# A change to a kernel

A Trainium2 kernel in raw Bass. Each change is traced through the code before it is run; then its result is given, and at the end why.

## The inputs

From the reference program:

~~~python
D_MODEL = 1024
BATCH = 1
SEQ = 512
DEPTH = 2
DEC_BATCH = 8
DEC_SEQ = 8
PAST_LEN = 4096
PAGE_SIZE = 128
N_MIXERS = 2
N_A_LAYERS = (DEPTH + 1) // 2
N_B_LAYERS = DEPTH // 2
CHUNK = 128
A_HEADS = 4
A_WIDTH = 3 * D_MODEL
A_HEAD_DIM = A_WIDTH // A_HEADS
CONV_WIDTH = 3
B_WIDTH = D_MODEL
N_GROUPS = 4
EXPERTS_PER_GROUP = 4
N_EXPERTS = N_GROUPS * EXPERTS_PER_GROUP
TOP_K_INNER = 2
D_EXPERT = D_MODEL // 4
PLE_DIM = 256
LN_EPS = 1e-5
DEEPNORM_ALPHA = (2 * DEPTH) ** 0.25
DEEPNORM_BETA = (8 * DEPTH) ** -0.25
kernel_name = "hybrid_chunkgmlp_shortconv_hmoe_step"
_drawn_inputs = setup_inputs
def setup_inputs(seed: int = 0) -> dict:
    key = jax.random.key(seed)
    ks = jax.random.split(key, 32)
    f32 = jnp.float32
    def nrm(k, shape, scale):
        return jax.random.normal(k, shape, f32) * scale
    return {
        "x_prompt": nrm(ks[0], (BATCH, SEQ, D_MODEL), 1.0),
        "x_sample": nrm(ks[1], (DEC_BATCH, DEC_SEQ, D_MODEL), 1.0),
        "state_conv": nrm(ks[2], (N_B_LAYERS, DEC_BATCH, CONV_WIDTH - 1, B_WIDTH), 1.0),
        "p_prompt": nrm(ks[3], (DEPTH, BATCH, SEQ, PLE_DIM), 1.0),
        "p_sample": nrm(ks[4], (DEPTH, DEC_BATCH, DEC_SEQ, PLE_DIM), 1.0),
        "a_w_in": nrm(ks[5], (N_A_LAYERS, D_MODEL, 2 * A_WIDTH), D_MODEL ** -0.5),
        "a_b_in": nrm(ks[6], (N_A_LAYERS, 2 * A_WIDTH), 0.02),
        "a_ln_g": 1.0 + nrm(ks[7], (N_A_LAYERS, A_WIDTH), 0.05),
        "a_ln_b": nrm(ks[8], (N_A_LAYERS, A_WIDTH), 0.02),
        "a_w_s": nrm(ks[9], (N_A_LAYERS, A_HEADS, CHUNK, CHUNK), 0.5 * CHUNK ** -0.5),
        "a_b_s": 1.0 + nrm(ks[10], (N_A_LAYERS, A_HEADS, CHUNK), 0.1),
        "a_w_out": nrm(ks[11], (N_A_LAYERS, A_WIDTH, D_MODEL), DEEPNORM_BETA * A_WIDTH ** -0.5),
        "b_w_in": nrm(ks[12], (N_B_LAYERS, D_MODEL, 3 * B_WIDTH), D_MODEL ** -0.5),
        "b_conv_w": nrm(ks[13], (N_B_LAYERS, CONV_WIDTH, B_WIDTH), CONV_WIDTH ** -0.5),
        "b_w_out": nrm(ks[14], (N_B_LAYERS, B_WIDTH, D_MODEL), DEEPNORM_BETA * B_WIDTH ** -0.5),
        "ln1_g": 1.0 + nrm(ks[15], (DEPTH, D_MODEL), 0.05),
        "ln1_b": nrm(ks[16], (DEPTH, D_MODEL), 0.02),
        "ln2_g": 1.0 + nrm(ks[17], (DEPTH, D_MODEL), 0.05),
        "ln2_b": nrm(ks[18], (DEPTH, D_MODEL), 0.02),
        "moe_w_group": nrm(ks[19], (DEPTH, D_MODEL, N_GROUPS), D_MODEL ** -0.5),
        "moe_b_group": nrm(ks[20], (DEPTH, N_GROUPS), 0.01),
        "moe_w_expert": nrm(ks[21], (DEPTH, D_MODEL, N_EXPERTS), D_MODEL ** -0.5),
        "moe_b_expert": nrm(ks[22], (DEPTH, N_EXPERTS), 0.01),
        "moe_w_gate_up": nrm(ks[23], (DEPTH, N_EXPERTS, D_MODEL, 2 * D_EXPERT), D_MODEL ** -0.5),
        "moe_w_down": nrm(ks[24], (DEPTH, N_EXPERTS, D_EXPERT, D_MODEL), DEEPNORM_BETA * D_EXPERT ** -0.5),
        "ple_w_gate": nrm(ks[25], (DEPTH, D_MODEL, D_MODEL), D_MODEL ** -0.5),
        "ple_b_gate": nrm(ks[26], (DEPTH, D_MODEL), 0.02),
        "ple_w_proj": nrm(ks[27], (DEPTH, PLE_DIM, D_MODEL), DEEPNORM_BETA * PLE_DIM ** -0.5),
    }
def setup_inputs(seed=0):
    import zlib
    import numpy as np
    out = dict(_drawn_inputs(seed))
    spreads = {}
    factors = {'a_ln_b': 2.884, 'moe_b_group': 24.546, 'moe_b_expert': 20.254, 'ple_b_gate': 8.0}
    for name, (base, spread) in spreads.items():
        noise = np.random.default_rng([zlib.crc32(name.encode()), seed]).standard_normal(out[name].shape)
        drawn = base * np.exp(spread * noise) if base else spread * noise
        out[name] = __import__('jax').numpy.asarray(drawn.astype(out[name].dtype))
    for name, factor in factors.items():
        out[name] = (out[name] * factor).astype(out[name].dtype)
    return out
~~~

## The kernel

This version passes the check below. Parts that the changes do not touch are left out, as marked.

~~~python
import concourse.bass as bass
from concourse import mybir
from contextlib import ExitStack
P = 128
D = 1024
KT = D // P
TP, TS = 512, 64
T = TP + TS
NT = 5
HALF = T // 2
AW = 3072
NH = 4
# ... lines 13 to 15 left out
RB, SB = 8, 8
DEPTH = 2
EPS = 1e-5
ALPHA = float((2 * DEPTH) ** 0.25)
UNIT = 2048
# ... lines 21 to 40 left out
M_P = [12 * AR, 0]
M_G = [M_P[0] + 8, 0]
M_CH = M_G[0] + 8
M_B = M_CH + 16
# ... lines 45 to 50 stand in the diff
    def enter(self, it, per):
        self.base, self.it, self.per, self.k = self.base + self.k, it, per, 0
    def leave(self, n):
        assert self.k == self.per, (self.k, self.per)
        self.base, self.k, self.it, self.per = self.base + self.per * n, 0, 0, 0
    def link(self, ins):
        self.k += 1
        ins.then_inc(self.sem, 1)
        self.eng.wait_ge(self.sem, self.base + self.k + (self.it * self.per if self.per else 0))
def trunk(nc, x_in, outs):
# ... lines 61 to 63 left out
    x_prompt = x_in["x_prompt"][0].rearrange("(i p) d -> p i d", p=P)
    x_sample = x_in["x_sample"].rearrange("b s d -> (b s) d")
    w_in = x_in["a_w_in"][0]
    w_out = x_in["a_w_out"][0]
    bw_in = x_in["b_w_in"][0]
    bw_out = x_in["b_w_out"][0]
    v_dram = nc.dram_tensor("v_scratch", (NT, P, AW), f32).ap()
# ... lines 71 to 80 left out
        return nc.alloc_sbuf_tensor_at(name, shape, dt, offset=off)
    def new(name, shape, dt=f32):
# ... lines 83 to 88 left out
    NCOL = 96
    XCOLS = KT * T + 64
# ... lines 91 to 93 left out
    xT = new("xT", [P, XCOLS])
    XH0 = top[0]
    xhi = new("x_hi", [P, XCOLS], f32r)
    xlo = new("x_lo", [P, XCOLS], f32r)
    XH1 = top[0]
    ident = new("ident", [P, P])
    below = new("below", [P, P])
    ones = new("ones", [P, P])
    ones_r = new("ones_r", [P, P], f32r)
# ... lines 103 to 105 left out
    eps = new("eps", [P, 1])
    cols = new("cols", [P, NCOL])
    wst = new("w_spatial", [P, NH, P])
    wss = new("w_spatial_s", [TS, NH, TS])
    bsx = new("b_spatial", [P, NH, P + TS], f32r)
# ... lines 111 to 121 left out
    xtok = at("x_tok", [P, NT, D], f32, S0)
    colsrc = at("cols_src", [NCOL, P], f32, S0 + 20480)
    wsrc = at("w_spatial_src", [P, NH, P], f32, S0 + 20992)
    bsrc = at("b_spatial_src", [1, NH, P], f32, S0 + 23040)
    bss = at("b_spatial_all", [1, NH, P + TS], f32, S0 + 25088)
    bsl = at("b_spatial_low", [1, NH, P + TS], f32r, S0 + 28160)
    vst = at("v_stage", [P, 2, NT, 256], f32, S0)
    bvb = at("v_bias", [P, AW], f32, S0 + 35104)
# ... lines 130 to 201 left out
        return yg3[0:n, k, :] if i % 4 == 3 else yg[0:n, i % 4, k, :]
    ctx = ExitStack()
    with ctx:
        ps = ctx.enter_context(nc.psum_tensor("ps", [P, 8, 512], f32))
# ... lines 206 to 212 stand in the diff
        yg_ld = [sem(f"y_gathered{j}") for j in range(4)]
        ov_ld, ovx_ld = [sem("ovf_w0"), sem("ovf_w1")], [sem("ovf_x0"), sem("ovf_x1")]
# ... lines 215 to 220 stand in the diff
        xT_ok, xhi_ok, xlo_ok = sem("xT_ready"), sem("xhi_ready"), sem("xlo_ready")
        vps_done, vz_done, vg_done, vs_done, v_st = sem("v_product"), sem("v_biased"), sem("v_gelu"), sem("v_stats_done"), [sem("v_stored0"), sem("v_stored1")]
        vn_ok, vstate_st, sg_done, gm_done = sem("v_normed"), sem("v_state_stored"), sem("gate_product"), sem("g_done")
        u_done, gh_done, gl_done = sem("u_done"), sem("g_hi_done"), sem("g_lo_done")
        o_done = sem("out_added")
        pp_done = sem("ple_proj_copied")
        st_ok, sq_ok, rs_ok, nz_ok, ng_ok, nb_ok = sem("stats_ready"), sem("std_ready"), sem("rstd_ready"), sem("normed"), sem("norm_scaled"), sem("norm_done")
        x_st = sem("x_stored")
        p_turn, ph_ok, pl_ok = sem("p_turned"), sem("pT_hi_ready"), sem("pT_lo_ready")
        r_turn, r_cp, r_mm = sem("router_turned"), sem("router_copied"), sem("router_product")
        r_ex, r_ex_ok, m_ok, rank_ok, ab_ok, ab_used, idx_ok = sem("exp_asked"), sem("exp_ready"), sem("onehot_ready"), sem("rank_ready"), sem("slot_onehot_ready"), sem("slot_onehot_used"), sem("idx_ready")
        xs_ok, ym_ok, cb_ok = sem("x_scaled"), sem("first_rows_weighted"), sem("first_rows_added")
        xtp, eth_ok, etl_ok = sem("xg_turned"), sem("xgT_hi_ready"), sem("xgT_lo_ready")
        si_ok, a_ok, at_ok, ath_ok, atl_ok = sem("silu_done"), sem("a_ready"), sem("a_turned"), sem("aT_hi_ready"), sem("aT_lo_ready")
        y_cp, y_st = sem("y_copied"), sem("y_stored")
        ov = [{n: sem(f"ovf_{n}{l}") for n in ("turned", "copied", "gu", "silu", "a", "aturned", "acopied", "y", "ycopied", "stored")} for l in range(DEPTH)]
        sg_ok, pe_ok = sem("gate_ready"), sem("layer_done")
        c_ok, cx_ok = sem("c_copied"), sem("cx_ready")
        past_t, last_ok, last_t, last_cp, cs_st = sem("past_turned"), sem("last_ready"), sem("last_turned"), sem("last_copied"), sem("conv_state_stored")
        out_cp, out_st = sem("rows_copied"), [sem("rows_stored0"), sem("rows_stored1")]
        dch, pch = sem("vector_chain"), sem("pool_chain")
        block = ctx.enter_context(nc.Block())
        def tok(i):
            return P if i < NT - 1 else TS
# ... lines 245 to 254 left out
        def turned_bank(n):
            return 4 + 2 * (n % 2)
# ... lines 257 to 272 left out
        def wait_used(eng, d, it=0, step=0):
# ... lines 274 to 279 left out
            elif d >= 4:
                eng.wait_ge(vps_done, it * (NT * step) + NT * (d - 3))
        TR_IN = 0
# ... lines 283 to 289 stand in the diff
            nc.allow_non_contiguous_dma(reason="rows of weight units")
            def load_unit(d, j, src, n=UNIT, shape=None, it=None, wait=None):
                if wait is not None:
                    sp.wait_ge(split_done, wait)
                sp.dma_start(raw[:, j, 0:n] if shape is None else raw[:, j, 0:n].rearrange("p (k c) -> p k c", c=shape),
                             src).then_inc(wld[j], 16)
            def cols8(w, c0):
# ... lines 297 to 306 stand in the diff
            with sp.Fori(0, AR) as it:
                for j in range(2):
                    load_unit(0, j, cols8(w_in, it * 512 + 256 * j), shape=256, wait=it * 4 + (U_A + j - 3))
                for j in range(2):
                    load_unit(0, 2 + j, rows4(w_out, it * 512, 512 * j), shape=512, wait=it * 4 + (U_A + 2 + j - 3))
            for l in range(DEPTH):
                for j in range(4):
                    load_unit(0, j, x_in["ple_w_proj"][l][:, 256 * j:256 * j + 256].rearrange("(k p) c -> p k c", p=P),
                              n=512, shape=256, wait=U_P[l] + j - 3)
                g_src, d_src = x_in["moe_w_gate_up"][l], x_in["moe_w_down"][l]
                def expert_load(e, src, width, it=None):
                    d = U_E[l] + e
                    sp.wait_ge(split_done, d - 3 if it is None else it * 12 + (d - 3))
                    sp.dma_start(raw[:, e % 4, :].rearrange("p (k c) -> p k c", c=width), src).then_inc(wld[e % 4], 16)
# ... lines 321 to 334 left out
                sp.wait_ge(idx_ok, 3 * (l + 1))
                n = sp.value_load(n_ovf[0:1, 0:1], min_val=0, max_val=OVF)
                with sp.If(n > 0):
                    sp.wait_ge(split_done, U_G[l])
# ... lines 339 to 346 left out
                    with sp.Fori(1, OVF) as i:
                        sp.wait_ge(ov[l]["y"], i)
                        ovf_load(i)
                    sp.wait_ge(ov[l]["y"], OVF)
                for j in range(4):
                    load_unit(0, j, cols8(x_in["ple_w_gate"][l], 256 * j), shape=256, wait=U_G[l] + j - 3)
                if l == 0:
                    with sp.Fori(0, 2) as it:
                        for j in range(4):
                            load_unit(0, j, cols8(bw_in, it * 512 + (D * (1 + j % 2) + 256 * (j // 2))), shape=256,
                                      wait=it * 4 + (U_CH + j - 3))
                    with sp.Fori(0, BR) as it:
                        for j in range(2):
                            load_unit(0, j, cols8(bw_in, it * 512 + 256 * j), shape=256, wait=it * 4 + (U_B + j - 3))
                        for j in range(2):
                            load_unit(0, 2 + j, rows4(bw_out, it * 512, 512 * j), shape=512, wait=it * 4 + (U_B + 2 + j - 3))
            for i in range(NT):
                sp.wait_ge(out_cp, i + 1)
                dst = y_prompt[:, i, :] if i < 4 else y_sample
                sp.dma_start(dst, o_sb[0:tok(i), i % 2, :]).then_inc(out_st[i % 2], 16)
            sp.wait_ge(out_st[0], 48)
            sp.wait_ge(out_st[1], 32)
# ... lines 369 to 374 stand in the diff
            pool.dma_start(colsrc[64:80, :], x_in["ln2_g"].rearrange("l (f p) -> (l f) p", p=P)).then_inc(small_ld, 16)
# ... lines 376 to 405 stand in the diff
                    dst = v_dram[:, :, ds(it * 512 + 256 * j, 256)]
                    pool.dma_start(dst[0:4].rearrange("i p c -> p i c"), vst[:, j, 0:4, :]).then_inc(v_st[j], 16)
                    pool.dma_start(dst[4, 0:TS, :], vst[0:TS, j, 4, :]).then_inc(v_st[j], 16)
            def vrows(r):
                pool.dma_start(vc[:, 0:4, :], v_dram[0:4, :, ds(r * 512, 512)].rearrange("i p c -> p i c")).then_inc(vc_ld, 16)
                pool.dma_start(vc[0:TS, 4, :], v_dram[4, 0:TS, ds(r * 512, 512)]).then_inc(vc_ld, 16)
            def vparams(r):
                for n, name in enumerate(("a_ln_g", "a_ln_b")):
                    pool.dma_start(gb[:, n, :], x_in[name][0:1, ds(r * 512, 512)].to_broadcast([P, 512])).then_inc(vc_ld, 16)
            def vstate(r):
# ... lines 416 to 421 stand in the diff
            with pool.Fori(1, VU // 2) as it:
                v_store(it)
            pool.wait_ge(vz_done, V_DONE)
# ... lines 425 to 437 left out
            for l in range(DEPTH):
                pool.wait_ge(mt_done, M_P[l] - KT)
                for n, g in enumerate((x_in["ln1_g"], x_in["ln1_b"])):
                    pool.dma_start(lnp[:, n, :], g[l:l + 1, :].to_broadcast([P, D])).then_inc(ln_ld, 16)
                pool.dma_start(p_tok[:, 0:4, :], x_in["p_prompt"][l, 0].rearrange("(i p) d -> p i d", p=P)).then_inc(p_ld, 16)
                pool.dma_start(p_tok[0:TS, 4, :], x_in["p_sample"][l].rearrange("b s d -> (b s) d")).then_inc(p_ld, 16)
                pool.dma_start(wr[:, :, 0:4], x_in["moe_w_group"][l].rearrange("(k p) c -> p k c", p=P)).then_inc(wr_ld, 16)
                pool.dma_start(wr[:, :, 4:20], x_in["moe_w_expert"][l].rearrange("(k p) c -> p k c", p=P)).then_inc(wr_ld, 16)
                pool.dma_start(br[:, 0:4], x_in["moe_b_group"][l:l + 1, :].to_broadcast([P, 4])).then_inc(wr_ld, 16)
                pool.dma_start(br[:, 4:20], x_in["moe_b_expert"][l:l + 1, :].to_broadcast([P, 16])).then_inc(wr_ld, 16)
                for i in range(NT):
                    pool.wait_ge(ng_ok, NT * l + i + 1)
                    pool.tensor_tensor(xtok[:, i, :], xtok[:, i, :], lnp[:, 1, :], ALU.add).then_inc(nb_ok, 1)
                    pool.wait_ge(nb_ok, NT * l + i + 1)
                    pool.dma_start(x_dram[l][P * i:P * i + tok(i), :], xtok[0:tok(i), i, :]).then_inc(x_st, 16)
# ... lines 453 to 474 left out
                def norm2(rows):
                    for i in range(NT):
                        if i >= 4:
                            pool.wait_ge(st_ok, 2 * NT * l + NT + i - 3)
                        for k in range(2):
                            pool.indirect_dma_start(out=yrows(i, tok(i), k), out_offset=None, in_=y_dram[l][0:rows, :],
                                                    in_offset=bass.IndirectOffsetOnAxis(ap=pos_u[0:tok(i), i, k:k + 1], axis=0)).then_inc(yg_ld[i % 4], 16)
                    pool.wait_ge(xs_ok, l + 1)
                    for i in range(3, NT):
                        t = tok(i)
                        pool.wait_ge(ym_ok, 2 * l + i - 2)
                        pool.tensor_tensor(xtok[0:t, i, :], xtok[0:t, i, :], yrows(i, t, 0), ALU.add).then_inc(cb_ok, 1)
# ... lines 487 to 490 left out
                if l == 0:
                    pool.wait_ge(pe_ok, KT)
                    pool.dma_start(past[:, :], x_in["state_conv"][0].rearrange("b w d -> (b w) d")).then_inc(past_ld, 16)
# ... lines 494 to 498 left out
        def _(act):
            def hi(d, it=0, step=0):
                j = d % 4
                n = 512 if U_P[0] <= d < U_E[0] or U_P[1] <= d < U_E[1] else UNIT
                assert step % 4 == 0
                act.wait_ge(wld[j], it * (4 * step) + loads_of_slot(d))
                wait_used(act, d, it, step)
# ... lines 506 to 535 stand in the diff
            for n in (VU - 2, VU - 1):
                v_unit(n)
            act.wait_ge(rs_ok, 1)
            act.activation(rstd[:, :], rstd[:, :], ACT.Sqrt).then_inc(sq_ok, 1)
            def a_round(r, it, step, split):
                for fl in range(ROUND):
                    act.wait_ge(gl_done, it * (ROUND * step) + (ROUND * r + fl - 1)) if (r or step or fl >= 2) else None
                    act.wait_ge(mt_done, it * (12 * step) + (M_A + 12 * r + fl + 1))
                    act.wait_ge(cols_ok, 1)
                    act.activation(halves(gf[:, fl % 2, :]), pair(fl % 2), ACT.Gelu,
                                   bias=cols[:, ds(it * (ROUND * step) + (C_BU + ROUND * r + fl), 1)]).then_inc(u_done, 1)
# ... lines 547 to 549 left out
                    act.activation(ghi[:, fl, :], gf[:, fl % 2, :], ACT.Copy).then_inc(gh_done, 1)
# ... lines 551 to 556 left out
            def norm_tile(l, which, i):
                n = 2 * NT * l + NT * which + i
                act.wait_ge(st_ok, n + 1)
                act.activation(rstd[:, i:i + 1], mv[:, i, 1:2], ACT.Sqrt, bias=eps[:, 0:1]).then_inc(sq_ok, 1)
                act.wait_ge(rs_ok, 1 + n + 1)
                if which == 0:
                    b = turned_bank(TR_N1[l] + i)
                    dst, src = xtok[:, i, :].rearrange("p (b t) -> p b t", b=2), ps[:, b:b + 2, :]
                else:
                    dst, src = xtok[:, i, :], xtok[:, i, :]
                act.activation(dst, src, ACT.Identity, bias=nmr[:, i:i + 1], scale=rstd[:, i:i + 1]).then_inc(nz_ok, 1)
            for l in range(DEPTH):
                norm_tile(l, 0, 0)
                norm_tile(l, 0, 1)
                for i in range(NT):
                    act.wait_ge(p_turn, NT * l + i + 1)
                    act.activation(pThi[:, :, P * i:P * i + tok(i)],
                                   ps[:, i % 4, 0:2 * P].rearrange("p (k t) -> p k t", t=P)[:, :, 0:tok(i)], ACT.Copy).then_inc(ph_ok, 1)
# ... lines 575 to 664 left out
                def n2_cols(i):
                    b = turned_bank(TR_N2[l] + i)
                    act.wait_ge(tr_done, TR_N2[l] + i + 1)
                    src = ps[:, b:b + 2, :].rearrange("p b (k t) -> p (b k) t", t=P)[:, :, 0:tok(i)]
# ... lines 669 to 688 left out
                for j in range(4):
                    if U_G[l] + j + AHEAD < U_END:
                        hi(U_G[l] + j + AHEAD)
                    for m in range(2):
# ... lines 693 to 696 left out
                        act.activation(halves(sgm[:, m, :]), pair(m), ACT.Sigmoid,
                                       bias=cols[:, C_BG + KT * l + mo:C_BG + KT * l + mo + 1]).then_inc(sg_ok, 1)
                if l == 0:
                    act.wait_ge(mt_done, M_G[0] + KT)
                    x_hi(pe_ok, KT)
                    for jj in range(4):
                        for m in range(2):
# ... lines 704 to 706 left out
                            act.activation(halves(c_sb[:, m, :]), pair(m), ACT.Copy).then_inc(c_ok, 1)
                        hi(U_CH + 2 * jj + AHEAD)
                        hi(U_CH + 2 * jj + 1 + AHEAD)
                    for r in range(BR):
                        for fl in range(ROUND):
                            q = ROUND * (AR + r) + fl
                            act.wait_ge(gm_done, q + 1)
                            act.activation(ghi[:, fl, :], gf[:, fl % 2, :], ACT.Copy).then_inc(gh_done, 1)
                            hi(U_B + 4 * r + fl + AHEAD)
                        if r == 0:
                            act.wait_ge(last_t, 1)
                            act.activation(last_o[:, :].rearrange("p (b t) -> p b t", b=2), ps[0:18, 6:8, :],
                                           ACT.Copy).then_inc(last_cp, 1)
            for i in range(NT):
                b = turned_bank(TR_OUT + i)
# ... lines 722 to 724 left out
                act.activation(o_sb[:, i % 2, :].rearrange("p (b t) -> p b t", b=2), ps[:, b:b + 2, :],
                               ACT.Copy).then_inc(out_cp, 1)
        @block.vector
        def _(dve):
            ch = Chain(dve, dch)
            def lo(d, it=0, step=0):
                j = d % 4
                n = 512 if U_P[0] <= d < U_E[0] or U_P[1] <= d < U_E[1] else UNIT
# ... lines 733 to 759 stand in the diff
            def v_unit(n, j, it=0, step=0):
                if n >= 2 or step:
                    dve.wait_ge(v_st[j % 2], it * (16 * step) + (n // 2) * 32)
                for i in range(NT):
                    dve.wait_ge(vps_done, it * (NT * step) + (NT * n + i + 1))
                    dve.tensor_tensor(vst[:, j % 2, i, :], ps[:, (NT * n + i) % 4, 0:256],
                                      bvb[:, ds(it * (256 * step) + 256 * n, 256)], ALU.add).then_inc(vz_done, 1)
                    if i == 2 and n + AHEAD >= 4:
                        lo(n + AHEAD, it, step)
                    if i >= 1:
# ... lines 770 to 778 stand in the diff
            for n in (VU - 2, VU - 1):
                v_unit(n, n)
            dve.wait_ge(vs_done, NT * VU)
# ... lines 782 to 784 left out
            dve.tensor_scalar(rstd[:, :], mv[:, :, 1], EPS, None, ALU.add).then_inc(rs_ok, 1)
            dve.wait_ge(sq_ok, 1)
            ch.link(dve.reciprocal(rstd[:, :], rstd[:, :]))
            ch.link(dve.scalar_tensor_tensor(out=nmr[:, :], in0=mv[:, :, 0], scalar=-1.0, in1=rstd[:, :], op0=ALU.mult, op1=ALU.mult))
            def v_norm(i):
                t = tok(i)
                ch.link(dve.tensor_scalar(vc[0:t, i, :], vc[0:t, i, :], rstd[0:t, i:i + 1], nmr[0:t, i:i + 1], ALU.mult, ALU.add))
                ch.link(dve.tensor_tensor(vc[0:t, i, :], vc[0:t, i, :], gb[0:t, 0, :], ALU.mult))
                dve.tensor_tensor(vc[0:t, i, :], vc[0:t, i, :], gb[0:t, 1, :], ALU.add).then_inc(vn_ok, 1)
            def gate_product(r, fl, it, step, split):
# ... lines 795 to 799 left out
                dve.tensor_tensor(gf[:, fl % 2, TP:T], gf[:, fl % 2, TP:T], ps[:, b + 1, 0:TS], ALU.mult).then_inc(gm_done, 1)
# ... lines 801 to 803 left out
            def g_low(q, fl):
                dve.wait_ge(gh_done, q + 1)
                dve.tensor_tensor(glo[:, fl, :], gf[:, fl % 2, :], ghi[:, fl, :].bitcast(f32), ALU.subtract).then_inc(gl_done, 1)
            def add_out(m0, o0, mo, it=0, step=0):
# ... lines 808 to 810 left out
                x = halves(xk(xT, mo, 0, T))
                dve.tensor_tensor(x, x, pair(mo % 2), ALU.add).then_inc(o_done, 1)
# ... lines 813 to 822 left out
                            dve.wait_ge(vc_ld, it * (64 * step) + 64 * (r + 2))
                        v_norm(mo - 2)
                    add_out(M_A + 12 * r, KT * r, mo, it, step)
# ... lines 826 to 832 stand in the diff
                a_round(1, it, 1, lambda j: lo(U_A + 4 + j + AHEAD, it, 4))
            ch.leave(AR - 2)
            a_round(AR - 1, 0, 0, lambda j: lo(U_P[0] - 4 + j + AHEAD), norm=False)
            def rstd_of(i, n):
                dve.wait_ge(sq_ok, 1 + n)
                ch.link(dve.reciprocal(rstd[:, i:i + 1], rstd[:, i:i + 1]))
                dve.scalar_tensor_tensor(out=nmr[:, i:i + 1], in0=mv[:, i, 0:1], scalar=-1.0, in1=rstd[:, i:i + 1],
                                         op0=ALU.mult, op1=ALU.mult).then_inc(rs_ok, 1)
            def scale_of(i, n):
                dve.wait_ge(nz_ok, n)
                dve.tensor_tensor(xtok[:, i, :], xtok[:, i, :], lnp[:, 0, :], ALU.mult).then_inc(ng_ok, 1)
            def first_max(src, oh, mx):
                ch.link(dve.tensor_reduce(out=s5[:, mx, :], in_=src, op=ALU.max, axis=AX.X))
                ch.link(dve.tensor_tensor(oh, src, s5[:, mx, :].unsqueeze(2).to_broadcast([P, NT, 4]), ALU.is_equal))
                ch.link(dve.tensor_tensor(oh, oh, minus4, ALU.mult))
                ch.link(dve.tensor_reduce(out=s5[:, 7, :], in_=oh, op=ALU.min, axis=AX.X))
                ch.link(dve.tensor_tensor(oh, minus4, s5[:, 7, :].unsqueeze(2).to_broadcast([P, NT, 4]), ALU.is_equal))
            for l in range(DEPTH):
# ... lines 851 to 988 left out
                with dve.If(n > 0):
                    o = ov[l]
                    with dve.Fori(0, OVF) as i:
                        dve.wait_ge(o["silu"], i + 1)
                        dve.tensor_tensor(act_a[:, 1, :], act_a[:, 0, :], ps[:, 0, F:2 * F], ALU.mult).then_inc(o["a"], 1)
# ... lines 994 to 997 left out
                for i in range(NT + 1):
                    if i < NT:
# ... lines 1000 to 1003 left out
                        for k in range(0 if i < 3 else 1, 2):
                            ch.link(dve.scalar_tensor_tensor(out=xtok[0:t, i, :], in0=yrows(i, t, k), scalar=wtop[0:t, k, i:i + 1],
                                                             in1=xtok[0:t, i, :], op0=ALU.mult, op1=ALU.add))
                        for h in range(2):
                            ins = dve.bn_stats(vstat[:, i, h, :], xtok[:, i, 512 * h:512 * h + 512])
# ... lines 1009 to 1012 left out
                dve.wait_ge(tr_free, TF_N2[l] + NT)
                for k in range(KT):
                    x, c = xk(xT, k, 0, T), KT * l + k
                    dve.tensor_scalar(x, x, cols[:, C_G2 + c:C_G2 + c + 1], cols[:, C_B2 + c:C_B2 + c + 1], ALU.mult, ALU.add).then_inc(xT_ok, 1)
                def x_lo(n):
# ... lines 1018 to 1024 stand in the diff
                    for m in range(2):
                        mo = 2 * j + m
                        dve.wait_ge(sg_ok, KT * l + mo + 1)
# ... lines 1028 to 1035 stand in the diff
                    for m in range(2):
                        ins = dve.memset(cx[:, m, 0:2], 0.0)
                    ch.link(ins)
                    def conv_tile(f, m):
                        own = cx[:, m, 2 + TP:].rearrange("p (b t) -> p b t", t=2 + SB)
                        dve.tensor_copy(own[:, :, 0:2], pastT[:, f, :].rearrange("p (b w) -> p b w", w=2))
                        for h, (c0, c1) in enumerate(((0, HALF), (HALF, TP))):
                            dve.tensor_tensor(cx[:, m, 2 + c0:2 + c1], c_sb[:, m, c0:c1], ps[:, 2 * m + h, c0 - HALF * h:c1 - HALF * h], ALU.mult)
                        dve.tensor_tensor(own[:, :, 2:], c_sb[:, m, TP:T].rearrange("p (b t) -> p b t", t=SB),
                                          ps[:, 2 * m + 1, TP - HALF:HALF].rearrange("p (b t) -> p b t", t=SB), ALU.mult).then_inc(cx_ok, 1)
                        dve.wait_ge(cx_ok, f + 1)
                        o_p, o_s = conv[:, f, 0:TP], conv[:, f, TP:T].rearrange("p (b t) -> p b t", t=SB)
                        w = [cols[:, C_CW + KT * n + f:C_CW + KT * n + f + 1] for n in range(3)]
                        dve.tensor_scalar(o_p, cx[:, m, 0:TP], w[0], None, ALU.mult)
                        ch.link(dve.tensor_scalar(o_s, own[:, :, 0:SB], w[0], None, ALU.mult))
                        for n in (1, 2):
                            dve.scalar_tensor_tensor(out=o_p, in0=cx[:, m, n:n + TP], scalar=w[n], in1=o_p, op0=ALU.mult, op1=ALU.add)
                            ch.link(dve.scalar_tensor_tensor(out=o_s, in0=own[:, :, n:n + SB], scalar=w[n], in1=o_s, op0=ALU.mult, op1=ALU.add))
                        dve.tensor_copy(last[:, f, 0:2], cx[:, m, TP:TP + 2])
                        dve.tensor_copy(last[:, f, 2:].rearrange("p (b w) -> p b w", w=2), own[:, :, SB:SB + 2]).then_inc(last_ok, 1)
# ... lines 1056 to 1062 left out
                    for r in range(BR):
                        for fl in range(ROUND):
                            q = ROUND * (AR + r) + fl
                            dve.wait_ge(mt_done, M_B + 12 * r + fl + 1)
                            dve.tensor_tensor(halves(gf[:, fl % 2, :]), halves(conv[:, ROUND * r + fl, :]), pair(fl % 2), ALU.mult).then_inc(gm_done, 1)
# ... lines 1068 to 1075 left out
        def _(pe):
# ... lines 1077 to 1102 left out
            def first_tile(x0):
                for k in range(KT):
                    pe.wait_ge(xlo_ok, x0 + k + 1)
                    ins = dense_tile(0, 0, 0, KT, w8, xhi, xlo, xview, k, k + 1)
# ... lines 1107 to 1142 stand in the diff
                    v_unit(4 + j, j, it, 4)
            pe.wait_ge(vz_done, V_DONE)
            pe.wait_ge(bsl_ld, 16)
            pe.wait_ge(ones_ok, 1)
            pe.wait_ge(blk_ld, 16 * RB)
# ... lines 1148 to 1164 left out
            def a_round(r, it, step):
                def u_tile(fl):
# ... lines 1167 to 1172 left out
                    dense_tile(fl % 2, fl // 2, P * (fl % 2), KT, w8, xhi, xlo, xview).then_inc(mt_done, 1)
# ... lines 1174 to 1200 left out
            for l in range(DEPTH):
# ... lines 1202 to 1358 left out
                for i in range(NT):
                    if i >= 2:
                        pe.wait_ge(tr_free, TF_N2[l] + i - 1)
                    pe.wait_ge(nz_ok, 2 * NT * l + NT + i + 1)
                    turn_rows(TR_N2[l] + i, xtok[:, i, :])
                pe.wait_ge(atl_ok, NE * (l + 1))
                for mo in range(KT):
                    if mo % 2 == 0:
                        pe.wait_ge(split_done, U_G[l] + mo // 2 + 1)
                    if mo >= 2:
                        pe.wait_ge(sg_ok, KT * l + mo - 1)
# ... lines 1370 to 1376 stand in the diff
                        ins = pe.transpose(ps[:, 6, 2 * RB * k:2 * RB * k + 2 * RB], past[:, k * P:k * P + P], ident[0:2 * RB, 0:2 * RB])
                    ins.then_inc(past_t, 1)
                    for jj in range(4):
                        for part in range(2):
                            pe.wait_ge(split_done, U_CH + 2 * jj + part + 1)
                            for m in range(2):
# ... lines 1383 to 1385 left out
                                    pe.wait_ge(cx_ok, 2 * jj - 1 + m)
                                else:
                                    pe.wait_ge(sg_ok, KT)
# ... lines 1389 to 1395 stand in the diff
                                pe.wait_ge(split_done, U_B + 4 * r + fl // 2 + 1)
                            if fl >= 2:
                                pe.wait_ge(gm_done, ROUND * (AR + r) + fl - 1)
# ... lines 1399 to 1402 left out
                            dense_tile(fl % 2, fl // 2, P * (fl % 2), KT, w8, xhi, xlo, xview).then_inc(mt_done, 1)
                        out_tiles(ROUND * (AR + r + 1), gm_done, ROUND * (AR + r + 1), KT * (AR + r), U_B + 4 * r + 2)
                        if r == 0:
                            pe.wait_ge(last_ok, KT)
                            for k in range(KT):
                                ins = pe.transpose(ps[0:18, 6 + k // 4, (k % 4) * P:(k % 4) * P + P], last[:, k, :], ident[:, :])
# ... lines 1409 to 1423 left out
    arrays, ins, outs = {}, {}, []
# ... lines 1425 to 1427 left out
        ins[name] = nc.dram_tensor(f"in_{name}", a.shape, _mybir.dt.from_np(a.dtype), kind="ExternalInput").ap()
    for i, (shape, dtype) in enumerate(_OUTS):
# ... lines 1430 to 1433 left out
~~~

## The check

Each version is built for the chip and then run in the instruction-level simulator with its race detector on. The run must end, and the outputs must be finite and agree with the reference within bounds. A version can fail by a data race, a semaphore race, a deadlock, NaN or inf, wrong values, a read of memory that it has not written, or a refusal by the build. The simulator fills memory that was never written with NaN and refuses most reads of bytes that still belong to an earlier tile. The race detector takes semaphore waits and drains, with what follows from them, as order. Queue order serves between TensorE's matmuls and transposes, except in the row-tile case below; on another engine it does not order a compute instruction's write after an earlier compute instruction's read, whatever the distance. It also counts as data races, when nothing orders them, two engines on one PSUM bank and 32-partition quadrant, reads included; two matmuls from different row tiles of one tiling mode into one bank and quadrant; and two Pool instructions in which different Q7 cores both read or both write the same 16 partitions, the cores being counted from each operand's start partition. A wait on an engine's compute instruction covers its earlier compute instructions. Most reads of SBUF or PSUM bytes last written under another tensor's name are refused, padding included.

## Change 1, to the kernel above

~~~diff
--- before.py
+++ after.py
@@ -45,6 +45,7 @@
 M_P[1] = M_B + 12 * BR
 M_G[1] = M_P[1] + 8
 AHEAD = 3
+XB = 2 * NT
 class Chain:
     def __init__(self, eng, sem):
         self.eng, self.sem, self.base, self.k, self.it, self.per = eng, sem, 0, 0, 0, 0
@@ -206,7 +207,8 @@
         def sem(name):
             return ctx.enter_context(nc.semaphore(name))
         wld = [sem(f"w_loaded{j}") for j in range(4)]
-        x_ld, small_ld, ws_ld, bv_ld = sem("x_loaded"), sem("small_loaded"), sem("ws_loaded"), sem("v_bias_loaded")
+        x_ld = [sem(f"x_loaded{i}") for i in range(NT)]
+        small_ld, ws_ld, bv_ld = sem("small_loaded"), sem("ws_loaded"), sem("v_bias_loaded")
         blk_ld, bsl_ld = sem("blocks_loaded"), sem("bias_low_loaded")
         vc_ld, ln_ld, p_ld, wr_ld, past_ld = sem("v_cols_loaded"), sem("ln_loaded"), sem("p_loaded"), sem("router_loaded"), sem("past_loaded")
         xg_ld = [sem("x_gathered0"), sem("x_gathered1")]
@@ -215,6 +217,7 @@
         hi_done, split_done = sem("w_hi_done"), sem("w_split_done")
         eu_used = sem("expert_unit_used")
         mt_done = sem("pair_done")
+        ident_ok, xs_sum, xs_scaled = sem("ident_ready"), sem("x_summed"), sem("x_alpha_ready")
         const_ok, cols_ok, ws_t, ws_cp, ws_ok = sem("consts_ready"), sem("cols_ready"), sem("ws_turned"), sem("ws_copied"), sem("ws_ready")
         bs_ok, bsh_ok, bsl_ok, ones_ok = sem("bias_spread"), sem("bias_high"), sem("bias_low"), sem("ones_ready")
         tr_done, tr_free = sem("turned"), sem("turned_free")
@@ -283,7 +286,7 @@
         TR_N1 = [NT, NT * 3]
         TR_N2 = [NT * 2, NT * 4]
         TR_OUT = NT * 5
-        TF_N2 = [NT, NT * 2]
+        TF_N2 = [0, NT]
         V_DONE = NT * VU
         @block.sync
         def _(sp):
@@ -297,10 +300,14 @@
                 return w[:, ds(c0, 256)].rearrange("(k p) c -> p k c", p=P)
             def rows4(w, r0, c0):
                 return w[ds(r0, 512), c0:c0 + 512].rearrange("(k p) c -> p k c", p=P)
-            sp.dma_start(xtok[:, 0:4, :], x_prompt).then_inc(x_ld, 16)
-            sp.dma_start(xtok[0:TS, 4, :], x_sample).then_inc(x_ld, 16)
-            for j in range(4):
-                load_unit(j, j, cols8(w_in, AW + 256 * j), shape=256)
+            def load_x(i):
+                src = x_prompt[:, i, :] if i < NT - 1 else x_sample
+                sp.dma_start(xtok[0:tok(i), i, :], src).then_inc(x_ld[i], 16)
+            for i in range(NT):
+                load_x(i)
+                if i in (0, 2, 4):
+                    load_unit(i // 2, i // 2, cols8(w_in, AW + 256 * (i // 2)), shape=256)
+            load_unit(3, 3, cols8(w_in, AW + 256 * 3), shape=256)
             with sp.Fori(1, VU // 4) as it:
                 for j in range(4):
                     load_unit(0, j, cols8(w_in, it * 1024 + (AW + 256 * j)), shape=256, wait=it * 4 + (U_V + j - 3))
@@ -369,6 +376,16 @@
         @block.gpsimd
         def _(pool):
             ch = Chain(pool, pch)
+            pool.memset(ones[:, :], 1.0)
+            ch.link(pool.memset(ident[:, :], 0.0))
+            pool.affine_select(out=ident[:, :], in_=ident[:, :], compare_op=ALU.not_equal, fill=1.0, base=0,
+                               pattern=[[-1, P]], channel_multiplier=1).then_inc(ident_ok, 1)
+            pool.dma_start(bvb[:, :], x_in["a_b_in"][0:1, AW:2 * AW].to_broadcast([P, AW])).then_inc(bv_ld, 16)
+            pool.memset(xhi[:, KT * T:].bitcast(f32), 0.0)
+            pool.memset(xlo[:, KT * T:].bitcast(f32), 0.0)
+            ch.link(pool.memset(xT[:, KT * T:], 0.0))
+            pool.memset(xtok[TS:P, 4, :], 0.0).then_inc(ident_ok, 1)
+            pool.wait_ge(ident_ok, 2)
             pool.dma_start(colsrc[0:24, :], x_in["a_b_in"][0, 0:AW].rearrange("(f p) -> f p", p=P)).then_inc(small_ld, 16)
             pool.dma_start(colsrc[24:40, :], x_in["ple_b_gate"].rearrange("l (f p) -> (l f) p", p=P)).then_inc(small_ld, 16)
             pool.dma_start(colsrc[40:64, :], x_in["b_conv_w"][0].rearrange("w (f p) -> (w f) p", p=P)).then_inc(small_ld, 16)
@@ -376,30 +393,15 @@
             pool.dma_start(colsrc[80:96, :], x_in["ln2_b"].rearrange("l (f p) -> (l f) p", p=P)).then_inc(small_ld, 16)
             pool.dma_start(wsrc[:, :, :], x_in["a_w_s"][0].rearrange("h t s -> t h s")).then_inc(ws_ld, 16)
             pool.dma_start(bsrc[:, :, :], x_in["a_b_s"]).then_inc(ws_ld, 16)
-            pool.dma_start(bvb[:, :], x_in["a_b_in"][0:1, AW:2 * AW].to_broadcast([P, AW])).then_inc(bv_ld, 16)
-            ch.link(pool.memset(ident[:, :], 0.0))
-            pool.memset(ones[:, :], 1.0)
             pool.memset(below[:, :], 1.0)
-            pool.memset(eps[:, :], EPS)
-            ch.link(pool.memset(xT[:, KT * T:], 0.0))
-            ch.link(pool.memset(xtok[TS:P, 4, :], 0.0))
+            ch.link(pool.memset(eps[:, :], EPS))
             ch.link(pool.memset(wss[:, :, :], 0.0))
-            pool.affine_select(out=ident[:, :], in_=ident[:, :], compare_op=ALU.not_equal, fill=1.0, base=0,
-                               pattern=[[-1, P]], channel_multiplier=1)
             pool.affine_select(out=below[:, :], in_=below[:, :], compare_op=ALU.is_gt, fill=0.0, base=0,
                                pattern=[[1, P]], channel_multiplier=-1)
             pool.iota(iota[:, :], pattern=[[1, P]], base=0, channel_multiplier=0, allow_small_or_imprecise_dtypes=True)
             pool.iota(iota_e[:, :], pattern=[[P, NE]], base=0, channel_multiplier=0, allow_small_or_imprecise_dtypes=True)
             ch.link(pool.iota(tokid[:, :], pattern=[[P, NT]], base=0, channel_multiplier=1, allow_small_or_imprecise_dtypes=True))
             pool.memset(tokid[TS:P, 4:5], 0.0).then_inc(const_ok, 1)
-            pool.wait_ge(ws_cp, 1)
-            pool.affine_select(out=wst[:, :, :], in_=wst[:, :, :], compare_op=ALU.is_ge, fill=0.0, base=0,
-                               pattern=[[0, NH], [1, P]], channel_multiplier=-1).then_inc(ws_ok, 1)
-            pool.wait_ge(ws_ok, 1)
-            for b in range(RB):
-                pool.dma_start(wss[SB * b:SB * b + SB, :, SB * b:SB * b + SB], wst[0:SB, :, 0:SB]).then_inc(blk_ld, 16)
-            pool.wait_ge(bsl_ok, 1)
-            pool.dma_start(bsx[1:2, :, :], bsl[:, :, :]).then_inc(bsl_ld, 16)
             def v_store(it):
                 for j in range(2):
                     pool.wait_ge(vg_done, it * (2 * NT) + NT * (j + 1))
@@ -416,6 +418,15 @@
                 pool.dma_start(v_state_p[:, ds(r * 512, 512)], vc[:, 3, :]).then_inc(vstate_st, 16)
                 pool.dma_start(v_state_s[:, ds(r * 512, 512)], vc[0:TS, 4, :]).then_inc(vstate_st, 16)
             v_store(0)
+            pool.wait_ge(ws_cp, 1)
+            pool.affine_select(out=wst[:, :, :], in_=wst[:, :, :], compare_op=ALU.is_ge, fill=0.0, base=0,
+                               pattern=[[0, NH], [1, P]], channel_multiplier=-1).then_inc(ws_ok, 1)
+            pool.wait_ge(ws_ok, 1)
+            for b in range(RB):
+                pool.dma_start(wss[SB * b:SB * b + SB, :, SB * b:SB * b + SB], wst[0:SB, :, 0:SB]).then_inc(blk_ld, 16)
+            pool.wait_ge(bsl_ok, 1)
+            pool.dma_start(bsx[1:2, :, :], bsl[:, :, :]).then_inc(bsl_ld, 16)
+            pool.wait_ge(bsl_ld, 16)
             pool.wait_ge(v_st[0], 32)
             pool.wait_ge(v_st[1], 32)
             vrows(0)
@@ -506,30 +517,28 @@
                 act.activation(whi[:, j, 0:n], raw[:, j, 0:n], ACT.Copy).then_inc(hi_done, 1)
             for i in range(NT):
                 act.wait_ge(tr_done, TR_IN + i + 1)
-                b = turned_bank(TR_IN + i)
-                src = ps[:, b:b + 2, :].rearrange("p b (k t) -> p (b k) t", t=P)[:, :, 0:tok(i)]
-                dst = xT[:, 0:KT * T].rearrange("p (k t) -> p k t", t=T)[:, :, P * i:P * i + tok(i)]
-                act.activation(dst, src, ACT.Copy).then_inc(tr_free, 1)
-                act.wait_ge(tr_free, TR_IN + i + 1)
-                act.activation(xhi[:, 0:KT * T].rearrange("p (k t) -> p k t", t=T)[:, :, P * i:P * i + tok(i)], dst,
-                               ACT.Copy).then_inc(xhi_ok, 1)
-                if i == 1:
+                for b in range(2):
+                    src = ps[:, turned_bank(TR_IN + i) + b, :].rearrange("p (k t) -> p k t", t=P)[:, :, 0:tok(i)]
+                    dst = xhi[:, 0:KT * T].rearrange("p (k t) -> p k t", t=T)[:, 4 * b:4 * b + 4, P * i:P * i + tok(i)]
+                    act.activation(dst, src, ACT.Copy).then_inc(xhi_ok, 1)
+                if i == 0:
                     hi(0)
-            act.activation(xhi[:, KT * T:], xT[:, KT * T:], ACT.Copy).then_inc(xhi_ok, 1)
             for d in range(1, 4):
                 hi(d)
-            act.wait_ge(bs_ok, 1)
-            act.activation(bsx[0:1, :, :], bss[:, :, :], ACT.Copy).then_inc(bsh_ok, 1)
-            act.wait_ge(const_ok, 1)
-            act.activation(ones_r[:, :], ones[:, :], ACT.Copy).then_inc(ones_ok, 1)
             def v_unit(n, it=0, step=0):
                 for i in range(NT):
                     act.wait_ge(vz_done, it * (NT * step) + (NT * n + i + 1))
                     act.activation(vst[:, n % 2, i, :], vst[:, n % 2, i, :], ACT.Gelu).then_inc(vg_done, 1)
                     if i == 1 and n + AHEAD >= 4:
                         hi(n + AHEAD, it, step)
-            for n in range(2):
-                v_unit(n)
+            v_unit(0)
+            act.wait_ge(xs_sum, 4)
+            act.activation(xT[:, 0:KT * T], xT[:, 0:KT * T], ACT.Copy, scale=ALPHA).then_inc(xs_scaled, 1)
+            act.wait_ge(bs_ok, 1)
+            act.activation(bsx[0:1, :, :], bss[:, :, :], ACT.Copy).then_inc(bsh_ok, 1)
+            act.wait_ge(const_ok, 1)
+            act.activation(ones_r[:, :], ones[:, :], ACT.Copy).then_inc(ones_ok, 1)
+            v_unit(1)
             with act.Fori(0, (VU - 4) // 4) as it:
                 for j in range(4):
                     v_unit(2 + j, it, 4)
@@ -733,27 +742,31 @@
                 dve.wait_ge(hi_done, it * step + (d + 1))
                 dve.tensor_tensor(wlo[:, j, 0:n], raw[:, j, 0:n], whi[:, j, 0:n].bitcast(f32), ALU.subtract).then_inc(split_done, 1)
             for i in range(NT):
-                v = [x[:, 0:KT * T].rearrange("p (k t) -> p k t", t=T)[:, :, P * i:P * i + tok(i)] for x in (xlo, xT, xhi)]
-                dve.wait_ge(xhi_ok, i + 1)
-                dve.tensor_tensor(v[0], v[1], v[2].bitcast(f32), ALU.subtract).then_inc(xlo_ok, 1)
-                if i == 1:
+                for b in range(2):
+                    src = ps[:, turned_bank(TR_IN + i) + b, :].rearrange("p (k t) -> p k t", t=P)[:, :, 0:tok(i)]
+                    h, low = [x[:, 0:KT * T].rearrange("p (k t) -> p k t", t=T)[:, 4 * b:4 * b + 4, P * i:P * i + tok(i)] for x in (xhi, xlo)]
+                    dve.wait_ge(xhi_ok, 2 * i + b + 1)
+                    dve.tensor_tensor(low, src, h.bitcast(f32), ALU.subtract).then_inc(xlo_ok, 1)
+                if i == 0:
                     lo(0)
-                    dve.wait_ge(ws_t, 1)
-                    dve.tensor_copy(cols[:, :], ps[:, 0, 0:NCOL]).then_inc(cols_ok, 1)
-                    dve.tensor_copy(wst[:, :, :], ps[:, 1, :].rearrange("p (h t) -> p h t", h=NH)).then_inc(ws_cp, 1)
-            dve.wait_ge(xhi_ok, NT + 1)
-            dve.tensor_tensor(xlo[:, KT * T:], xT[:, KT * T:], xhi[:, KT * T:].bitcast(f32), ALU.subtract).then_inc(xlo_ok, 1)
             for d in range(1, 4):
                 lo(d)
-            dve.wait_ge(ws_ld, 32)
-            dve.memset(bsx[:, :, :].bitcast(f32), 0.0)
-            dve.tensor_copy(bss[:, :, 0:P], bsrc[:, :, :])
-            for h in range(NH):
-                ins = dve.tensor_copy(bss[:, h, P:].rearrange("o (b t) -> o b t", t=SB),
-                                      bsrc[:, h, 0:SB].unsqueeze(1).to_broadcast([1, RB, SB]))
-            ins.then_inc(bs_ok, 1)
-            dve.wait_ge(bsh_ok, 1)
-            dve.tensor_tensor(bsl[:, :, :], bss[:, :, :], bsx[0:1, :, :].bitcast(f32), ALU.subtract).then_inc(bsl_ok, 1)
+            def x_again():
+                dve.wait_ge(xlo_ok, 2 * NT)
+                for c in range(4):
+                    s = slice(c * 2 * T, (c + 1) * 2 * T)
+                    dve.tensor_tensor(xT[:, s], xhi[:, s].bitcast(f32), xlo[:, s].bitcast(f32), ALU.add).then_inc(xs_sum, 1)
+            def small_tables():
+                dve.wait_ge(ws_t, 1)
+                dve.tensor_copy(cols[:, :], ps[:, 4, 0:NCOL]).then_inc(cols_ok, 1)
+                dve.tensor_copy(wst[:, :, :], ps[:, 5, :].rearrange("p (h t) -> p h t", h=NH)).then_inc(ws_cp, 1)
+                dve.memset(bsx[:, :, :].bitcast(f32), 0.0)
+                dve.wait_ge(ws_ld, 32)
+                dve.tensor_copy(bss[:, :, 0:P], bsrc[:, :, :])
+                for h in range(NH):
+                    ins = dve.tensor_copy(bss[:, h, P:].rearrange("o (b t) -> o b t", t=SB),
+                                          bsrc[:, h, 0:SB].unsqueeze(1).to_broadcast([1, RB, SB]))
+                ins.then_inc(bs_ok, 1)
             def v_stats(n, j, it, step, i):
                 dve.wait_ge(vg_done, it * (NT * step) + (NT * n + i + 1))
                 dve.bn_stats(vstat[:, i, ds(it * step + n, 1), :].rearrange("p a b -> p (a b)"), vst[:, j % 2, i, :]).then_inc(vs_done, 1)
@@ -770,9 +783,12 @@
                         v_stats(n, j, it, step, i - 1)
                 v_stats(n, j, it, step, NT - 1)
             dve.wait_ge(bv_ld, 16)
-            dve.wait_ge(bsl_ld, 16)
-            for j in range(2):
-                v_unit(j, j)
+            v_unit(0, 0)
+            x_again()
+            small_tables()
+            v_unit(1, 1)
+            dve.wait_ge(bsh_ok, 1)
+            dve.tensor_tensor(bsl[:, :, :], bss[:, :, :], bsx[0:1, :, :].bitcast(f32), ALU.subtract).then_inc(bsl_ok, 1)
             with dve.Fori(0, (VU - 4) // 4) as it:
                 for j in range(4):
                     v_unit(2 + j, j, it, 4)
@@ -826,7 +842,7 @@
             dve.wait_ge(vc_ld, 64)
             for i in range(NT):
                 v_norm(i)
-            ch.link(dve.tensor_scalar(xT[:, :], xT[:, :], ALPHA, None, ALU.mult))
+            dve.wait_ge(xs_scaled, 1)
             a_round(0, 0, 0, lambda j: lo(U_A + j + AHEAD))
             with dve.Fori(0, AR - 2) as it:
                 ch.enter(it, 2 * NT)
@@ -1018,7 +1034,7 @@
                     for k in range(KT):
                         dve.wait_ge(xhi_ok, n + k + 1)
                         dve.tensor_tensor(xk(xlo, k, 0, T), xk(xT, k, 0, T), xk(xhi, k, 0, T).bitcast(f32), ALU.subtract).then_inc(xlo_ok, 1)
-                x_lo(NT + 1 + 2 * KT * l)
+                x_lo(XB + 2 * KT * l)
                 for j in range(4):
                     if U_G[l] + j + AHEAD < U_END:
                         lo(U_G[l] + j + AHEAD)
@@ -1028,8 +1044,8 @@
                         ch.link(dve.tensor_tensor(sgm[:, m, :], sgm[:, m, :], ppT[:, mo, :], ALU.mult))
                         dve.tensor_tensor(xk(xT, mo, 0, T), xk(xT, mo, 0, T), sgm[:, m, :], ALU.add).then_inc(pe_ok, 1)
                 if l == 0:
-                    x_lo(NT + 1 + KT)
-                    dve.wait_ge(xlo_ok, NT + 1 + 2 * KT)
+                    x_lo(XB + KT)
+                    dve.wait_ge(xlo_ok, XB + 2 * KT)
                     ch.link(dve.tensor_scalar(xT[:, :], xT[:, :], ALPHA, None, ALU.mult))
                     dve.wait_ge(past_t, 1)
                     ch.link(dve.tensor_copy(pastT[:, :, :], ps[:, 6, 0:KT * RB * 2].rearrange("p (k c) -> p k c", k=KT)))
@@ -1107,36 +1123,38 @@
                 ins.then_inc(mt_done, 1)
             def gview(g, k, h):
                 return g[:, k, HALF * h:HALF * h + HALF]
-            pe.wait_ge(const_ok, 1)
-            pe.wait_ge(x_ld, 32)
+            pe.wait_ge(ident_ok, 2)
             def input_turn(i):
+                pe.wait_ge(x_ld[i], 16)
                 if i >= 2:
-                    pe.wait_ge(tr_free, i - 1)
+                    pe.wait_ge(xlo_ok, 2 * (i - 1))
                 turn_rows(TR_IN + i, xtok[:, i, :])
             input_turn(0)
             input_turn(1)
-            pe.wait_ge(small_ld, 80)
-            pe.wait_ge(ws_ld, 32)
-            pe.transpose(ps[:, 0, 0:NCOL], colsrc[:, :], ident[0:NCOL, 0:NCOL])
-            for h in range(NH):
-                ins = pe.transpose(ps[:, 1, h * P:h * P + P], wsrc[:, h, :], ident[:, :])
-            ins.then_inc(ws_t, 1)
+            def small_turns():
+                pe.wait_ge(xlo_ok, 2 * NT)
+                pe.wait_ge(small_ld, 80)
+                pe.wait_ge(ws_ld, 32)
+                pe.transpose(ps[:, 4, 0:NCOL], colsrc[:, :], ident[0:NCOL, 0:NCOL])
+                for h in range(NH):
+                    ins = pe.transpose(ps[:, 5, h * P:h * P + P], wsrc[:, h, :], ident[:, :])
+                ins.then_inc(ws_t, 1)
             def v_unit(n, j, it=0, step=0):
                 pe.wait_ge(split_done, it * step + (n + 1))
                 for i in range(NT):
                     if n == 0:
                         if i + 2 < NT:
                             input_turn(i + 2)
-                        if i < 2:
-                            pe.wait_ge(ws_cp, 1)
-                        pe.wait_ge(xlo_ok, i + 1 if i < NT - 1 else NT + 1)
+                        pe.wait_ge(xlo_ok, 2 * (i + 1))
                     q = NT * n + i
                     if q >= 4 or step:
                         pe.wait_ge(vz_done, it * (NT * step) + (q - 3))
                     products(ps[:, q % 4, 0:256],
                              [(xk(xhi, k, P * i, P), xk(xlo, k, P * i, P), w8(whi, j, k, 0, 256), w8(wlo, j, k, 0, 256))
                               for k in range(KT)]).then_inc(vps_done, 1)
-            for n in range(4):
+            v_unit(0, 0)
+            small_turns()
+            for n in range(1, 4):
                 v_unit(n, n)
             with pe.Fori(0, VU // 4 - 1) as it:
                 for j in range(4):
@@ -1370,7 +1388,7 @@
                     if mo:
                         dense_tile(mo % 2, mo // 2, P * (mo % 2), KT, w8, xhi, xlo, xview).then_inc(mt_done, 1)
                     else:
-                        first_tile(NT + 1 + 2 * KT * l)
+                        first_tile(XB + 2 * KT * l)
                 if l == 0:
                     pe.wait_ge(past_ld, 16)
                     for k in range(KT):
@@ -1389,7 +1407,7 @@
                                 if jj or part or m:
                                     dense_tile(m, (2 * jj + part) % 4, P * m, KT, w8, xhi, xlo, xview).then_inc(mt_done, 1)
                                 else:
-                                    first_tile(NT + 1 + KT)
+                                    first_tile(XB + KT)
                     for r in range(BR):
                         for fl in range(ROUND):
                             if fl % 2 == 0:
~~~

### Trace

1. Hunk by hunk.
 - `XB = 2 * NT` is 10.
 - `x_ld` becomes five semaphores; `ident_ok`, `xs_sum` and `xs_scaled` are new.
 - `TF_N2` goes from [5, 10] to [0, 5].
 - SP loads the rows tile by tile, interleaved with weight units 0 to 3.
 - Pool builds `ident`, `ones`, the three column tails and the `xtok` tail first; `bvb` loads earlier; the `wst`, `wss` and `bsx` work moves behind `v_store(0)`.
 - ACT writes `xhi` from PSUM in halves, drops the `xT` copy and the tail copy, and later scales `xT`.
 - DVE writes `xlo` from PSUM, rebuilds `xT` in `x_again`, and runs `small_tables` after unit 0.
 - DVE loses its ALPHA multiply and waits `xs_scaled`.
 - The `x_lo` and `first_tile` bases become XB-based.
 - PE waits `ident_ok` and `x_ld[i]`, and moves the small transposes to banks 4 and 5.

2. Row loads. `load_x(i)` raises `x_ld[i]` by 16 once, and `input_turn(i)` waits exactly that, so each full count belongs to one DMA. Units 0, 1 and 2 go out at i = 0, 2, 4, and unit 3 afterwards. Slots 0 to 3 are each filled once, as before.

3. Pool start. The `ident` memset is linked before `affine_select`, which raises `ident_ok` to 1. The memsets of the `xhi`, `xlo` and `xT` tails follow, the last one linked. The memset of `xtok[TS:P, 4, :]` raises `ident_ok` to 2. That last one starts at partition 64, so its cores differ from those of its neighbours. Can it race with them? The link on the `xT` tail stands before it and `pool.wait_ge(ident_ok, 2)` after it, so both sides are ordered. The Trainium skill says program order does not hold Q7 cores against each other; these waits do.

4. The other Pool instruction at partition 64 is `pool.memset(tokid[TS:P, 4:5], 0.0).then_inc(const_ok, 1)`. The linked `iota` stands before it. What follows it is no longer `ws_cp` but `v_store(0)`, which waits `vg_done` 10. Values 6 to 10 come from ACT's `v_unit(1)`, behind `act.wait_ge(const_ok, 1)`. The later `affine_select` on `wst` is therefore ordered after the memset.

5. Tails. Product tile 4 reads columns 512 to 639 from each k base: 64 of its own, then 64 of the next k, and for k = 7 the 64 tail columns. All tile columns are present at `xlo_ok` 10. The tails of `xhi` and `xlo` are zeroed by Pool under their own names, and PE passed `ident_ok` 2, which covers the earlier memsets. The f32 bitcast write into an f32r tensor has the same form as the memset of `bsx`, and every operand is SBUF, which Pool may write.

6. PSUM in the input turns. Tile i uses banks 4,5 for even i and 6,7 for odd i. ACT copies half b and raises `xhi_ok` to 2i+b+1; DVE then reads that half while ACT moves to the other bank. Does PE overwrite too soon? `input_turn(2)` waits `xlo_ok` 2, which is both halves of tile 0; `input_turn(4)` waits 6, both halves of tile 2. Each `xlo` write follows its `xhi` copy, so ACT's reads are covered too. DVE's subtract has one PSUM input and one SBUF input, which is legal.

7. Unit 0 progress. PE turns tiles 0 and 1, then waits `split_done` 1. ACT does both halves of tile 0, then `hi(0)`; DVE does both, then `lo(0)`. Neither needs tile 2 for that, so PE continues. Product i waits 2(i+1): 2, 4, 6, 8, 10. Tile 4 is turned before product 2, so 10 is reachable. Only q = 4 waits `vz_done`, for 1, which DVE gives once `bv_ld` is in. No cycle appears.

8. `vst` lies over `xtok`: unit 0 writes bytes 0 to 5119, inside rows 0 and 1. DVE writes only after `vps_done` 1, which follows turns 0, 1 and 2 on PE. Unit 1 writes 5120 to 10239, rows 1 and 2, later still. No live row is hit.

9. Small transposes. `small_turns` waits `xlo_ok` 10, so all reads of banks 4 and 5 are over. `colsrc` starts at S0+20480, beyond `vst`. Its 24+16+24+16+16 = 96 rows are covered by `small_ld` 80. DVE reads banks 4 and 5 after `ws_t`, while PE returns to banks 0 to 3. PE's dropped `ws_cp` wait protected banks 0 and 1, no longer used here. The next use outside the v products follows `pe.wait_ge(vz_done, V_DONE)`, later than DVE's copies.

10. Could the engines stall between units 0 and 1? ACT after `v_unit(0)` needs `xs_sum` 4, `bs_ok` and `const_ok`. DVE gives the first in `x_again` and the second in `small_tables`, after `ws_t` from PE. Pool gives `const_ok` without waiting for them. DVE's `v_unit(1)` needs `vg_done` from ACT, which is already released. `hi(4)` waits `vps_done` 5, then `lo(4)` waits `hi_done` 5; ACT reaches `hi(4)` at `vz_done` 7, and DVE has given 8. `bsh_ok` comes before ACT's unit 1, so DVE's `bsl` write proceeds and Pool passes `bsl_ok`. DVE's unit 2 needs `v_st[0]` 32, sent by `v_store(0)` before Pool blocks. It is free of a cycle.

11. `bsx`: DVE's memset comes before `bs_ok`; ACT writes row 0 after it; DVE reads `bss` and row 0 after `bsh_ok`; the DMA to row 1 follows `bsl_ok`. Where `vc` lies is left out. If it covers these staging buffers, `vrows(0)` stands behind `ws_cp`, `bsl_ok` and the new `bsl_ld` wait, which close the PE, ACT, DVE and DMA reads.

12. `xT`. Four chunks of 2T fill 8T = 4608 columns. `xlo_ok` 10 orders DVE's own `xlo` writes, and `xhi_ok` 10 was waited earlier. The sum hi+lo returns x up to the rounding of the low part. ACT scales in place after `xs_sum` 4, and DVE waits `xs_scaled` before `add_out`. The round products read unscaled `xhi` and `xlo`, as before. ALPHA is applied once. The tail of `xT` is zero, and reaches DVE's later whole multiply through `ident_ok`, PE and ACT. `Copy` with an immediate scale fits the form func(scale*in+bias) that the Trainium skill gives under "ScalarE: Activation LUTs".

13. The removed ALPHA link also held DVE after `v_norm`. The final `v_norm` write signals `vn_ok` for its readers, and later rewrites of `vc` wait `vc_ld`. The chain counts its own links, so bases follow on DVE and on Pool.

14. Counts. `xhi_ok` and `xlo_ok` end the input at 10 rather than 6. Layer 0 uses 10 to 18, block B 18 to 26, layer 1 starts at XB+16 = 26: all printed uses match. `tr_free` loses its first five increments, and `TF_N2` drops by five; DVE waits 5 and then 10. Possible uses in left-out lines cannot be checked.

15. `const_ok` on PE. PE no longer waits it, yet `pe.wait_ge(ones_ok, 1)` follows ACT's `const_ok` wait, so later uses of `below` and `ones` stay ordered. DVE obtains the same through `vg_done` 6.

16. Weighing. No printed access lacks an order and no wait lacks a source. The riskiest new access is tile 4's read of the Pool-written tails, closed by `pe.wait_ge(ident_ok, 2)`; next is the reuse of banks 4 and 5, closed by `pe.wait_ge(xlo_ok, 2 * NT)`. What remains is the left-out lines on `tr_free` and the builder's view of the f32r tails. The forecast is a pass.

Verdict before the run: it passes the check (chance of passing: 86 in 100).

### Result

The version passed the check.

## Why change 1 passed

A near version failed with a data race:

~~~text
RaceCondition: Serialization hazard (Pool instruction with Q7 core 4 writing SBUF partitions 64-79 then Pool instruction with Q7 core 0 writing SBUF partitions 64-79): the earlier instruction is Pool instruction #12 and engine Pool is only synchronized with Pool instructions through #6 when the current instruction issues; two Q7 cores both reading, or both writing, the same 16 SBUF partitions at the same time can corrupt data and hang the Pool engine (seen on trn2 hardware). Make the Pool engine wait for the earlier instruction's completion before it issues the current one.
Earlier instruction:
I-813 :  PL Memset out=[dt.float32@xT_52_set+4608:[[4672, 128], [1, 64]]] mode=Const constant=0 
[cut]
~~~

From that version to this one (the hunks that bear on the fault; 6 others are left out):

~~~diff
--- before.py
+++ after.py
@@ -384,6 +384,7 @@
             pool.memset(xhi[:, KT * T:].bitcast(f32), 0.0)
             pool.memset(xlo[:, KT * T:].bitcast(f32), 0.0)
-            pool.memset(xT[:, KT * T:], 0.0)
+            ch.link(pool.memset(xT[:, KT * T:], 0.0))
             pool.memset(xtok[TS:P, 4, :], 0.0).then_inc(ident_ok, 1)
+            pool.wait_ge(ident_ok, 2)
             pool.dma_start(colsrc[0:24, :], x_in["a_b_in"][0, 0:AW].rearrange("(f p) -> f p", p=P)).then_inc(small_ld, 16)
             pool.dma_start(colsrc[24:40, :], x_in["ple_b_gate"].rearrange("l (f p) -> (l f) p", p=P)).then_inc(small_ld, 16)
~~~

The easiest place to break was the new Pool run-up. `pool.memset(xT[:, KT * T:], 0.0)` covers 128 partitions from start 0, so core 4 writes partitions 64-79. The next instruction, `pool.memset(xtok[TS:P, 4, :], 0.0)`, starts at partition 64, so core 0 writes them. Here `ch.link(...)` around the first makes Pool wait for its completion, and that wait covers the earlier memsets too.

The near version lacked the link. Its message names the `xT` memset as the earlier instruction, #12, with Pool synchronized only through #6. The later instruction is cut off, but core 0 on 64-79 right after it makes the `xtok` memset the likely one. Before the change, both memsets were already linked, which protected them.

The added `pool.wait_ge(ident_ok, 2)` guards the other side: `pool.memset(below[:, :], 1.0)` follows with only DMA issues between. A version with the link but without that wait is not run.

The deciding rule comes from the message and the check: two Q7 cores must not write the same 16 partitions without a completion wait or an explicit drain between the instructions. The GPSIMD page of the Trainium skill supports the premise that consecutive Pool instructions are no barrier between cores.

The trace in hindsight. The forecast was right. Step 3 decided it: it asked whether the `xtok` memset at partition 64 could race with its neighbours and closed both sides with the link and the `ident_ok` wait. Step 4 did the same for the `tokid` memset. Step 16 ranked tile 4's tail read as riskiest, while the near version failed at the pair of step 3. Step 11 left the place of `vc` open and step 14 the unseen uses of `tr_free`; both rested on left-out lines. The pass shows no fault under this check from those, or from the f32r tails that step 16 left to the builder; it settles nothing about the chip.

To carry over. When Pool memsets are reordered or unlinked, check each one whose operand starts at a partition other than 0 against the Pool compute instructions before and after it, and wherever different Q7 cores both read or both write the same 16 partitions, find a completion wait or an explicit drain between the two.
